# A change to a kernel

A Trainium2 kernel in Tile. Each change is traced through the code before it is run; then its result is given, and at the end why.

## The inputs

From the reference program:

~~~python
D_MODEL = 1024
BATCH = 1
SEQ = 512
DEPTH = 2
GRID_W = 64
CTX_LEN = 256
N_EVEN = (DEPTH + 1) // 2
N_ODD = DEPTH // 2
EPS = 1e-6
NEG_INF = -1e30
N_MOD = 6
ROPE_THETA = 10000.0
ROT_AXIS = 32
A_HEADS = 4
A_HD = 64
A_VD = 2 * A_HD
A_QK = A_HEADS * 2 * A_HD
A_V = A_HEADS * A_VD
Q_BLOCK = 128
B_HEADS = 4
B_DK = 128
B_DV = 128
B_W = B_HEADS * B_DV
B_CONV = 4
B_CHUNK = 64
C_WIDTH = 512
C_BLOCKS = 8
C_BD = C_WIDTH // C_BLOCKS
C_CONV = 4
C_POW = 8.0
D_HEADS = 8
D_KV = 2
D_GROUP = D_HEADS // D_KV
D_HD = 64
WINDOW = 128
D_BLOCK = 128
FFN = 2816
FFN_CONV = 3
EVEN_SPLIT = (A_QK, A_QK, A_V, 3 * B_W, B_W, 2 * B_HEADS, 2 * B_HEADS)
EVEN_IN = sum(EVEN_SPLIT)
EVEN_OUT = A_V + B_W
ODD_SPLIT = (C_WIDTH, C_WIDTH, D_HEADS * D_HD, D_KV * D_HD, D_KV * D_HD)
ODD_IN = sum(ODD_SPLIT)
ODD_OUT = C_WIDTH + D_HEADS * D_HD
kernel_name = 'hybrid_diffusion_prefix_backbone'
~~~

The reference program's inputs, by name, type and shape:

~~~text
x: float32 [1, 512, 1024]
c: float32 [1, 1024]
ctx: float32 [1, 256, 1024]
c_ctx: float32 [1024]
w_ada: float32 [2, 1024, 6144]
b_ada: float32 [2, 6144]
norm_mix: float32 [2, 1024]
norm_ffn: float32 [2, 1024]
ffn_w_up: float32 [2, 1024, 5632]
ffn_conv: float32 [2, 3, 5632]
ffn_w_down: float32 [2, 2816, 1024]
final_norm: float32 [1024]
ev_w_in: float32 [1, 1024, 3600]
ev_w_out: float32 [1, 1024, 1024]
diff_lambda: float32 [1, 4, 64]
diff_subln: float32 [1, 128]
gdn_conv: float32 [1, 4, 1536]
gdn_a_log: float32 [1, 2, 4]
gdn_dt_bias: float32 [1, 2, 4]
gdn_norm: float32 [1, 128]
od_w_in: float32 [1, 1024, 1792]
od_w_out: float32 [1, 1024, 1024]
lru_conv: float32 [1, 4, 512]
lru_conv_b: float32 [1, 512]
lru_wa: float32 [1, 2, 8, 64, 64]
lru_ba: float32 [1, 2, 512]
lru_wx: float32 [1, 2, 8, 64, 64]
lru_bx: float32 [1, 2, 512]
lru_lambda: float32 [1, 2, 512]
swa_sink: float32 [1, 8]
~~~

## The kernel

This version passes the check below. Parts that the changes do not touch are left out, as marked.

~~~python
import math
from contextlib import ExitStack, contextmanager
import numpy as np
import concourse.bass as bass
import concourse.tile as tile
from concourse import mybir
F32 = mybir.dt.float32
F32R = mybir.dt.float32r
BF16 = mybir.dt.bfloat16
AF = mybir.ActivationFunctionType
ALU = mybir.AluOpType
AX = mybir.AxisListType
PSUM = bass.MemoryType.PSUM
DRAM = bass.MemoryType.DRAM
P = 128
D = 1024
KT = D // P
NC = 256
NL = 512
T = NC + NL
NCH = T // P
FFN = 2816
NH = FFN // P
EPS = 1e-6
NEG = -1e30
BIG = 1024
C0 = NC
L0C = 2 * NC
_SM = {}
_NSM = 0
def _reg(name, n):
    global _NSM
    _SM[name] = (_NSM, n)
    _NSM += n
# ... lines 35 to 40 left out
_CN = {}
_NCN = 0
def _regc(name, n):
    global _NCN
    _CN[name] = (_NCN, n)
    _NCN += n
# ... lines 47 to 49 left out
def _consts():
    c = np.zeros((P, _NCN), np.float32)
    def put(n, v):
        o, w = _CN[n]
        c[:, o:o + w] = v
# ... lines 55 to 68 left out
    col = np.tile(np.arange(64, dtype=np.float32), NL // 64)
# ... lines 70 to 87 left out
SEGS0 = ((NC, T), (0, NC))
SEGS1 = ((NC, NC + 256), (NC + 256, T))
HALVES = ((0, T // 2), (T // 2, T))
def _mt(w, cols):
    n = len(cols) // P
    a = np.asarray(w)[:, cols]
    k = a.shape[0] // P
    return np.ascontiguousarray(a.reshape(k, P, n, P).transpose(2, 1, 0, 3))
def _fm(v):
    v = np.asarray(v).reshape(-1, P)
    return v.T
# ... lines 99 to 103 left out
    sm = np.zeros((P, _NSM), np.float32)
    def put(n, v):
        o, w = _SM[n]
        sm[:, o:o + w] = v
# ... lines 108 to 145 left out
    rows = np.concatenate([r(512)] + [np.concatenate([r(512 + h * 64, 512 + h * 64 + 64),
                                                      r(512 + (4 + h) * 64, 512 + (4 + h) * 64 + 64)]) for h in range(4)])
# ... lines 148 to 162 left out
    def __init__(self, t):
        self.t = t
    def __getitem__(self, i):
        return self.t[i[0], i[1].start - NC:i[1].stop - NC]
class Norm:
    def __init__(self, k, xs, alloc, small=0):
        self.small = small
        self.k, self.nc, self.xs, self.alloc = k, k.nc, xs, alloc
        self.acc = alloc([P, T], F32, "acc")
        self.r = k.slot([P, T], F32, "rstd", k.sp)
    def add(self, m, seg=(0, T)):
        nc, a = self.nc, slice(*seg)
        if m == 0:
            nc.scalar.activation(self.acc[:, a], self.xs[0][:, a], AF.Square)
            return
        self.sq = self.alloc([P, T], F32, "sq")
        nc.scalar.activation(self.sq[:, a], self.xs[m][:, a], AF.Square)
        if m < KT - 1:
            nc.vector.tensor_tensor(self.acc[:, a], self.acc[:, a], self.sq[:, a], op=ALU.add)
    def finish(self, ps, seg=(0, T), sq=None):
        sq = sq or self.sq
        if self.small:
            nc, k, (a, b) = self.nc, self.k, seg
            n = (b - a) // P
            st = k.small(n, "st")
            for i in range(n):
                t = slice(a + i * P, a + i * P + P)
                nc.tensor.matmul(ps[:, i:i + 1], self.acc[:, t], k.c("ones")[:, 0:1], start=True, stop=False)
                nc.tensor.matmul(ps[:, i:i + 1], sq[:, t], k.c("ones")[:, 0:1], start=False, stop=True)
            nc.scalar.activation(st, ps[:, 0:n], AF.Sqrt, bias=k.c("eps"), scale=1.0 / D)
            nc.vector.reciprocal(st, st)
            for i in range(n):
                o = 256 + a + i * P
                nc.tensor.matmul(ps[:, o:o + P], st[:, i:i + 1].to_broadcast([P, P]), k.c("ident"), start=True, stop=True)
            nc.scalar.activation(self.r[:, a:b], ps[:, 256 + a:256 + b], AF.Copy)
        else:
            nc, (a, b) = self.nc, seg
            for i, j in ((NC, T), (0, NC)):
                i, j = max(i, a), min(j, b)
                if i < j:
                    nc.tensor.matmul(ps[:, 256 + i:256 + j], self.k.c("ones"), self.acc[:, i:j], start=True, stop=False)
                    nc.tensor.matmul(ps[:, 256 + i:256 + j], self.k.c("ones"), sq[:, i:j], start=False, stop=True)
            self.k.rstd_from(ps[:, 256 + a:256 + b], b - a, 1.0 / D, self.r[:, a:b])
        return self.r
class K:
    def __init__(self, ctx, tc, ap, out, dbg=None):
# ... lines 209 to 217 left out
        self.cp = ctx.enter_context(tc.tile_pool(name="cp", bufs=1))
        self.wr = ctx.enter_context(tc.tile_pool(name="wr", bufs=WRAW))
        self.sp = ctx.enter_context(tc.tile_pool(name="sp", bufs=SLOTS))
        self.whl = ctx.enter_context(tc.tile_pool(name="whl", bufs=WHL))
        self.cur = self.sp
        self.smt = self.cp.tile([P, _NSM], F32, name="smt")
        self.cst = self.cp.tile([P, _NCN], F32, name="cst")
        nc.sync.dma_start(self.smt, ap["sm"])
        nc.scalar.dma_start(self.cst, ap["cst"])
    def nm(self, s):
        self.n += 1
        return f"{s}_{self.n}"
    def sm(self, name, i=None, n=1):
        o, w = _SM[name]
        return self.smt[:, o:o + w] if i is None else self.smt[:, o + i:o + i + n]
    def c(self, name):
        o, w = _CN[name]
        return self.cst[:, o:o + w]
    def slot(self, shape, dt=F32, nm="s", pool=None, **kw):
        return (pool or self.cur).tile(shape, dt, tag="s", name=self.nm(nm), **kw)
    @contextmanager
    def slots(self, nm, n):
        with self.tc.tile_pool(name=nm, bufs=n, reuse_waits="tile") as p:
            old, self.cur = self.cur, p
            yield p
            self.cur = old
    def small(self, n, nm="t"):
        return self.cp.tile([P, n], F32, name=self.nm(nm))
    def big(self, nm="big", tag="big"):
        return self.pp.tile([P, BIG], F32, tag=tag, bufs=self.pcfg[tag], name=self.nm(nm))
    def sml(self, nm="sml", tag="sml"):
        return self.pp.tile([P, 512], F32, tag=tag, bufs=self.pcfg[tag], name=self.nm(nm))
    def acc(self, nm, tag="big", halves=False):
        o = P if halves else 256
        return self.big(nm, tag)[:, o:o + T]
    def gs(self, nm="gs"):
        return self.sml(nm, "gs")
    @contextmanager
    def psum(self, nm, **cfg):
        with self.tc.tile_pool(name=nm, bufs=1, space=PSUM, reuse_waits="tile") as pp:
            old = getattr(self, "pp", None), getattr(self, "pcfg", None)
            self.pp, self.pcfg = pp, cfg
            yield
            self.pp, self.pcfg = old
    @contextmanager
    def third(self):
        with self.tc.tile_pool(name=self.nm("whx"), bufs=2, reuse_waits="tile") as self.whx:
            yield
        self.whx = None
    def dump(self, name, t):
        if name in self.dbg:
            self.nc.sync.dma_start(self.dbg[name], t)
    def wload(self, src, nk, w=P):
        nc = self.nc
        raw = self.wr.tile([P, nk, w], F32, tag="raw", bufs=WRAW, name=self.nm("raw"))
        nc.sync.dma_start(raw, src)
        step = 4 * P // w if w >= P else nk
        his, los = [], []
        for a in range(0, nk, step):
            b = min(a + step, nk)
            self.nw += 1
            pool, n = (self.whx, 2) if self.whx and self.nw % 6 >= 4 else (self.whl, WHL)
            hi = pool.tile([P, b - a, w], F32R, tag="hi", bufs=n, name=self.nm("hi"))
            lo = pool.tile([P, b - a, w], F32R, tag="lo", bufs=n, name=self.nm("lo"))
            nc.scalar.activation(hi, raw[:, a:b], AF.Copy)
            eng = nc.gpsimd if self.lopool and self.nw % self.lopool == 0 else nc.vector
            eng.tensor_tensor(lo, raw[:, a:b], hi.bitcast(F32), op=ALU.subtract)
            his += [hi[:, i, :] for i in range(b - a)]
            los += [lo[:, i, :] for i in range(b - a)]
        return his, los
    def mm3(self, W, xs, segs):
        nc = self.nc
        hi, lo = W
        last = len(xs) - 1
        for n, (xh, xl) in enumerate(xs):
            for ps, a, b in segs:
                nc.tensor.matmul(ps, hi[n], xh[:, a:b], start=n == 0, stop=False)
                nc.tensor.matmul(ps, hi[n], xl[:, a:b], start=False, stop=False)
            for ps, a, b in segs:
                nc.tensor.matmul(ps, lo[n], xh[:, a:b], start=False, stop=n == last)
    def mm3_joint(self, Ws, pss, xs, segs):
        nc = self.nc
        last = len(xs) - 1
        for a, b in segs:
            for n, (xh, xl) in enumerate(xs):
                for (hi, lo), ps in zip(Ws, pss):
                    o = ps[:, a:b]
                    nc.tensor.matmul(o, hi[n], xh[:, a:b], start=n == 0, stop=False)
                    nc.tensor.matmul(o, lo[n], xh[:, a:b], start=False, stop=False)
                    nc.tensor.matmul(o, hi[n], xl[:, a:b], start=False, stop=n == last)
    def proj_joint(self, srcs, u, segs, nm="pj", tag="big"):
        Ws = [self.wload(src, KT) for src in srcs]
        pss = [self.acc(nm, tag) for _ in srcs]
        self.mm3_joint(Ws, pss, u, segs)
        return pss
    def segs(self, ps, lat=True, cx=True):
        if lat and cx:
            return [(ps[:, a:b], a, b) for a, b in HALVES]
        return [(ps[:, a:b], a, b) for a, b in (((NC, T),) if lat else ()) + (((0, NC),) if cx else ())]
    def split(self, y, w=T, pool=None, hpool=None, hp=0, **kw):
        nc = self.nc
        h = self.slot([P, T], F32R, "h", pool or hpool, **kw)
        l = self.slot([P, T], F32R, "l", pool, **kw)
        a = T - w
        if hp:
            nc.gpsimd.tensor_copy(h[:, a:T], y)
        else:
            nc.scalar.activation(h[:, a:T], y, AF.Copy)
        nc.vector.tensor_tensor(l[:, a:T], y, h[:, a:T].bitcast(F32), op=ALU.subtract)
        return h, l
    def rstd_from(self, ps_ap, w, scale, out, lnbias=None):
        nc = self.nc
        nc.scalar.activation(out, ps_ap, AF.Ln, bias=self.c("eps"), scale=scale)
        if lnbias is None:
            nc.scalar.activation(out, out, AF.Exp, scale=-0.5)
        else:
            nc.scalar.activation(out, out, AF.Exp, scale=-0.5, bias=lnbias)
        return out
    def modulate(self, xs, A, B, r, segs=SEGS0, us=None, vp=None, mp=()):
        nc = self.nc
        for a, b in segs:
            st = 0 if a >= NC else 1
            for kt in range(KT):
                h, l = us[kt][0][:, a:b], us[kt][1][:, a:b]
                if vp is None:
                    v = self.slot([P, b - a], F32, "v")
                else:
                    v = vp.tile([P, NL], F32, tag="v", name=self.nm("v"), bufs=NV)[:, 0:b - a]
                Ak, Bk = A[st][:, kt:kt + 1], B[st][:, kt:kt + 1]
                if kt in mp:
                    nc.gpsimd.tensor_tensor(v, xs[kt][:, a:b], r[:, a:b], op=ALU.mult)
                    nc.scalar.activation(v, v, AF.Identity, bias=Bk, scale=Ak)
                    nc.scalar.activation(h, v, AF.Copy)
                    nc.gpsimd.tensor_tensor(l, v, h.bitcast(F32), op=ALU.subtract)
                    continue
                nc.vector.scalar_tensor_tensor(v, xs[kt][:, a:b], Ak, r[:, a:b], op0=ALU.mult, op1=ALU.mult)
                nc.scalar.activation(h, v, AF.Identity, bias=Bk)
                nc.vector.scalar_tensor_tensor(l, v, Bk, h.bitcast(F32), op0=ALU.add, op1=ALU.subtract)
        return us
    def useg(self, pool):
        return [(self.slot([P, T], F32R, "uh", pool), self.slot([P, T], F32R, "ul", pool)) for _ in range(KT)]
    def conv(self, ps, taps, pl, y, lat_only=False, bias=None, main=None):
        nc = self.nc
        k = len(taps)
        m = pl if main is None else main
        a0 = NC if lat_only else 0
        if bias is None:
            nc.scalar.activation(y[:, a0:T], ps[:, a0:T], AF.Copy, scale=taps[m])
        else:
            nc.scalar.activation(y[:, a0:T], ps[:, a0:T], AF.Identity, scale=taps[m], bias=bias)
        regs = ((NC, T),) if lat_only else ((0, NC), (NC, T))
        for i in range(k):
# ... lines 370 to 372 left out
            for a, b in regs:
                o0, o1 = max(a, a - s), min(b, b - s)
                nc.vector.scalar_tensor_tensor(y[:, o0:o1], ps[:, o0 + s:o1 + s], taps[i], y[:, o0:o1],
                                               op0=ALU.mult, op1=ALU.add)
    def log1p_exp_neg_abs(self, x, n, nm):
        nc = self.nc
        t = self.slot([P, 4, n], F32, nm)
        e, z, z2, q = (t[:, i, :] for i in range(4))
        nc.vector.tensor_scalar(e, x, -1.0, None, op0=ALU.mult)
        nc.vector.tensor_tensor(e, e, x, op=ALU.min)
        nc.scalar.activation(e, e, AF.Exp)
        nc.vector.tensor_scalar(q, e, 2.0, None, op0=ALU.add)
        nc.vector.reciprocal(q, q)
        nc.vector.tensor_tensor(z, e, q, op=ALU.mult)
        nc.vector.tensor_tensor(z2, z, z, op=ALU.mult)
        nc.vector.tensor_scalar(q, z2, 2.0 / 15.0, 2.0 / 13.0, op0=ALU.mult, op1=ALU.add)
        for cf in (2.0 / 11.0, 2.0 / 9.0, 2.0 / 7.0, 2.0 / 5.0, 2.0 / 3.0, 2.0):
            nc.vector.tensor_tensor(q, q, z2, op=ALU.mult)
            nc.vector.tensor_scalar(q, q, cf, None, op0=ALU.add)
        nc.vector.tensor_tensor(q, q, z, op=ALU.mult)
        return q
    def softplus(self, x, n, nm):
        nc = self.nc
        q = self.log1p_exp_neg_abs(x, n, nm)
        nc.vector.scalar_tensor_tensor(q, x, 0.0, q, op0=ALU.max, op1=ALU.add)
        return q
    def ada_init(self):
        nc = self.nc
        self.sv = self.small(16, "sv")
        nc.scalar.activation(self.sv, self.sm("c"), AF.Tanh, scale=0.5)
        nc.vector.scalar_tensor_tensor(self.sv, self.sv, 1.0, self.sm("c"), op0=ALU.add, op1=ALU.mult)
        nc.vector.tensor_scalar(self.sv, self.sv, 0.5, None, op0=ALU.mult)
        nl = self.small(8, "nl")
        nc.vector.tensor_scalar(nl, self.sm("llam"), -1.0, None, op0=ALU.mult)
        sp = self.softplus(nl, 8, "spl")
        self.Aneg = self.small(8, "Aneg")
        nc.vector.tensor_scalar(self.Aneg, sp, -4.0, None, op0=ALU.mult)
        self.Apos = self.small(8, "Apos")
        nc.vector.tensor_scalar(self.Apos, sp, 4.0, None, op0=ALU.mult)
        self.hb = self.small(16, "hb")
        o0 = _SM["lba"][0]
        nc.vector.tensor_scalar(self.hb, self.smt[:, o0:o0 + 16], 0.5, None, op0=ALU.mult)
        self.mod = [[self.small(48, f"mod{l}{s}") for s in range(2)] for l in range(2)]
    def ada0(self, j, tag="sml"):
        nc = self.nc
        ps = self.sml("adaps", tag)
        for half in range(4):
            raw = self.adp.tile([P, 2, 512], F32, tag="raw", bufs=NAD, name=self.nm("adaw"))
            nc.sync.dma_start(raw, self.ap["ada0"][j][:, half * 2:half * 2 + 2, :])
            for k in range(2):
                kt = half * 2 + k
                nc.tensor.matmul(ps[0:2, :], self.sv[:, 2 * kt:2 * kt + 2], raw[:, k, :], start=kt == 0, stop=kt == KT - 1)
        rows = self.cp.tile([2, 512], F32, tag="rows", name=self.nm("rows"), bufs=1)
        nc.scalar.activation(rows, ps[0:2, :], AF.Copy)
        p2 = ps
        for f in range(4):
            nc.tensor.matmul(p2[:, 2 * f:2 * f + 2], rows[:, f * P:(f + 1) * P], self.c("ident")[0:2, 0:2], start=True, stop=True)
        v = p2[:, 0:8].rearrange("p (f s) -> p s f", s=2)
        for s in range(2):
            nc.vector.tensor_tensor(self.mod[0][s][:, 4 * j:4 * j + 4], v[:, s, :], self.sm("b_ada0", 4 * j, 4), op=ALU.add)
    def srow_init(self, pool, silu=True):
        nc = self.nc
        t = pool.tile([P, 3, D], F32, tag="srow", name=self.nm("srow"), bufs=1)
        self.srow, self.junk = t[:, 0:2, :], t[:, 2, :]
        nc.sync.dma_start(self.srow.rearrange("p s d -> p (s d)"), self.ap["crow"].to_broadcast([P, 2 * D]))
        if silu:
            nc.scalar.activation(self.srow, self.srow, AF.Silu)
        else:
            for s in range(2):
                nc.scalar.activation(self.junk, self.srow[:, s, :], AF.Tanh, scale=0.5)
                nc.vector.tensor_scalar(self.srow[:, s, :], self.srow[:, s, :], 0.5, None, op0=ALU.mult)
                nc.vector.scalar_tensor_tensor(self.srow[:, s, :], self.junk, 1.0, self.srow[:, s, :], op0=ALU.add, op1=ALU.mult)
    def ada_vec(self, src, l, j, streams, pool, raw=None):
        nc = self.nc
        raw = raw or self.wr.tile([P, D], F32, tag="raw", bufs=WRAW, name=self.nm("ada1w"))
        self.aq.dma_start(raw, src)
        junk = self.junk
        col = lambda s: self.mod[l][s][:, j:j + 1]
        if pool:
            nc.gpsimd.tensor_tensor(junk, raw, self.srow[:, 0, :], op=ALU.mult)
            nc.scalar.activation(junk, junk, AF.Copy, accum_out=col(0))
        elif streams == 2:
            nc.vector.scalar_tensor_tensor(junk, raw, 1.0, self.srow[:, 0, :], op0=ALU.mult, op1=ALU.mult, accum_out=col(0))
        if streams == 2 or not pool:
            i = streams - 1
            nc.vector.scalar_tensor_tensor(raw, raw, 1.0, self.srow[:, i, :], op0=ALU.mult, op1=ALU.mult, accum_out=col(i))
    def ada0_next(self, n):
        for _ in range(n):
            j = self.a0next
            self.ada_vec(self.ap["ada0t"][j - 16], 0, j, 2, True)
            self.a0next += 1
    def ada_bias(self, l, j0, j1, streams=2):
        for s in range(streams):
            m = self.mod[l][s][:, j0:j1]
            self.nc.vector.tensor_tensor(m, m, self.sm(f"b_ada{l}", j0, j1 - j0), op=ALU.add)
    def AB(self, l, m, g, streams=2):
        nc = self.nc
        A, B = [], []
        for s in range(streams):
            a = self.small(8, "A")
            nc.vector.scalar_tensor_tensor(a, self.mod[l][s][:, 8 * (m + 1):8 * (m + 2)], 1.0, self.sm(g), op0=ALU.add, op1=ALU.mult)
            A.append(a)
            B.append(self.mod[l][s][:, 8 * m:8 * (m + 1)])
        return A, B
    def loadx(self, pool=None, eng=None):
        xs = []
        for kt in range(KT):
            x = self.slot([P, T], F32, "x", pool)
            (eng or self.nc.sync).dma_start(x, self.ap["xT"][:, kt, :])
            xs.append(x)
        return xs
    def resid(self, xs, m, ps, segs, l, mi):
        nc = self.nc
        for a, b in segs:
            nc.vector.scalar_tensor_tensor(xs[m][:, a:b], ps[:, a:b],
                                           self.mod[l][0 if a >= NC else 1][:, 8 * mi + m:8 * mi + m + 1],
                                           xs[m][:, a:b], op0=ALU.mult, op1=ALU.add)
    def headnorm(self, os, nrm, gain, extra=None):
# ... lines 491 to 501 left out
        for i, o in enumerate(os):
            nc.vector.scalar_tensor_tensor(o, o, gain, nrm[:, i, :], op0=ALU.mult, op1=ALU.mult)
            if extra is not None:
                nc.gpsimd.tensor_tensor(o, o, extra[i], op=ALU.mult)
    def lam_prep(self):
        nc = self.nc
        s1 = self.small(1, "s1")
        s2 = self.small(1, "s2")
        jk = self.slot([P, 64], F32, "jk")
        lv = self.sm("lamv")
        nc.vector.scalar_tensor_tensor(jk, lv[:, 0:64], 1.0, lv[:, 64:128], op0=ALU.mult, op1=ALU.mult, accum_out=s1)
        nc.vector.scalar_tensor_tensor(jk, lv[:, 128:192], 1.0, lv[:, 192:256], op0=ALU.mult, op1=ALU.mult, accum_out=s2)
        nc.scalar.activation(s1, s1, AF.Exp)
        nc.scalar.activation(s2, s2, AF.Exp)
        self.nlam = self.small(1, "nlam")
        nc.vector.tensor_tensor(self.nlam, s2, s1, op=ALU.subtract)
        lam_init = 0.8 - 0.6 * math.exp(0.0)
        nc.vector.tensor_scalar(self.nlam, self.nlam, -lam_init, None, op0=ALU.add)
        self.sg = self.small(1, "sg")
        nc.vector.tensor_scalar(self.sg, self.sm("subln"), 1.0 - lam_init, None, op0=ALU.mult)
    def attn_head(self, h, qk, Vh, o, pool, ae):
        nc = self.nc
        ident = self.c("ident")
        for (t0, nt, k1) in ((2, 2, T), (4, 2, T), (0, 2, NC)):
            nkt = k1 // P
            wts = [pool.tile([P, 3, 256], F32, tag="wT", name=self.nm("wT"), bufs=NWT) for _ in range((nkt + 2) // 3)]
            for qi in range(nt):
                qt = t0 + qi
                es = []
                st = pool.tile([P, 6], F32, tag="st", name=self.nm("st"), bufs=8)
                for m in range(2):
# ... lines 533 to 540 left out
                    e = ae.tile([P, T], F32, tag="e", name=self.nm("e"), bufs=NE)
# ... lines 542 to 546 left out
                for g in range(0, nkt, 3):
                    gn = min(3, nkt - g)
                    pt = self.sml("pT")
                    for j in range(gn):
                        nc.tensor.transpose(pt[:, j * P:j * P + P], es[0][:, (g + j) * P:(g + j + 1) * P], ident)
                    nc.scalar.activation(wts[g // 3][:, 0:gn, qi * P:qi * P + P],
                                         pt[:, 0:gn * P].rearrange("p (a b) -> p a b", a=gn), AF.Copy)
            po = self.sml("pav")
            for kt in range(nkt):
                nc.tensor.matmul(po[:, 0:nt * P], Vh[:, kt * P:kt * P + P], wts[kt // 3][:, kt % 3, 0:nt * P],
                                 start=kt == 0, stop=kt == nkt - 1)
            nc.scalar.activation(o[:, t0 * P:(t0 + nt) * P], po[:, 0:nt * P], AF.Copy)
    def gdn_scalars(self, ps):
        nc = self.nc
        ab = self.slot([16, T], F32, "ab")
        nc.vector.tensor_copy(ab, ps[0:16, :])
        pt = self.gs("abT")
        for c in range(NCH):
            nc.tensor.transpose(pt[:, 16 * c:16 * c + 16], ab[:, c * P:c * P + P], self.c("ident")[0:16, 0:16])
        v = pt[:, 0:96].rearrange("p (c s m) -> p s c m", s=2, m=8)
        t = self.slot([P, 2, 48], F32, "raw")
        a, b = t[:, 0, :], t[:, 1, :]
        m = "p (c m) -> p c m"
        b3, a3 = b.rearrange(m, m=8), a.rearrange(m, m=8)
        nc.vector.tensor_scalar(b3, v[:, 0], -1.0, None, op0=ALU.mult)
        for c in range(NCH):
            nc.vector.tensor_tensor(a3[:, c], v[:, 1, c], self.sm("dtb"), op=ALU.add)
        spb = self.softplus(b, 48, "spb")
        g = self.softplus(a, 48, "spg")
        ea = self.small(8, "ea")
        nc.scalar.activation(ea, self.sm("alog"), AF.Exp)
        g3 = g.rearrange(m, m=8)
        for c in range(NCH):
            nc.vector.scalar_tensor_tensor(g3[:, c], g3[:, c], -1.0, ea, op0=ALU.mult, op1=ALU.mult)
        pg = self.gs("G")
        nc.tensor.matmul(pg[:, 0:48], self.c("trif"), g, start=True, stop=True)
        nc.tensor.matmul(pg[:, 48:96], self.c("trir"), g, start=True, stop=True)
        nc.tensor.matmul(pg[:, 96:144], self.c("ones"), g, start=True, stop=True)
        nc.tensor.matmul(pg[:, 144:192], self.c("jrev"), spb, start=True, stop=True)
        G = self.small(48, "Gt")
        G3 = G.rearrange(m, m=8)
        for d in range(2):
            nc.vector.tensor_copy(G3[:, :, 4 * d:4 * d + 4], pg[:, 48 * d:48 * d + 48].rearrange(m, m=8)[:, :, 4 * d:4 * d + 4])
        nc.vector.tensor_copy(spb.rearrange(m, m=8)[:, :, 4:8], pg[:, 144:192].rearrange(m, m=8)[:, :, 4:8])
        self.gl = self.small(48, "gl")
        nc.scalar.activation(self.gl, pg[:, 96:144], AF.Exp)
        self.kds = self.small(48, "kds")
        nc.vector.tensor_tensor(self.kds, pg[:, 96:144], G, op=ALU.subtract)
        nc.vector.tensor_tensor(self.kds, self.kds, spb, op=ALU.subtract)
        nc.scalar.activation(self.kds, self.kds, AF.Exp)
        self.neg = self.small(48, "neg")
        nc.scalar.activation(self.neg, G, AF.Exp)
        nc.vector.tensor_scalar(self.neg, self.neg, -1.0, None, op0=ALU.mult)
        self.Gb = self.small(48, "Gb")
        nc.vector.tensor_tensor(self.Gb, G, spb, op=ALU.add)
        self.nGb = self.small(48, "nGb")
        nc.vector.tensor_scalar(self.nGb, self.Gb, -1.0, None, op0=ALU.mult)
        pr = self.gs("GT")
        nc.tensor.transpose(pr[0:48, 0:P], G, self.c("ident"))
        gt = self.slot([48, P], F32, "GT")
        nc.vector.tensor_copy(gt, pr[0:48, 0:P])
        self.gdr = self.dp.tile([48, P], F32, name="gdr")
        nc.sync.dma_start(self.gdr, gt)
    def col(self, t, n):
        d, h = n // 4, n % 4
        i = 8 * self.cs[d] + 4 * d + h
        return t[:, i:i + 1]
    def grow(self, dst):
        for d in range(2):
            i = 8 * self.cs[d] + 4 * d
            self.nc.sync.dma_start(dst[:, 4 * d:4 * d + 4, :], self.gdr[i:i + 4, :].unsqueeze(0).to_broadcast([P, 4, P]))
    def chunk(self, d):
        c = self.cs[d]
        return slice(c * P, c * P + P)
    def loc(self, t, d):
        v = t[:, :, self.chunk(d)]
        return v if d == 0 else v[:, :, ::-1]
    def gdn_init(self):
        nc, gp = self.nc, self.gp
        self.S = [gp.tile([P, 4, P], F32, name=f"S{d}") for d in range(2)]
        self.XT = gp.tile([P, 8, P], F32, name="XT")
        self.X64 = gp.tile([64, 8, 64], F32, name="X64")
        nc.gpsimd.memset(self.XT.rearrange("p n t -> p (n t)"), 0.0)
        nc.gpsimd.memset(self.X64.rearrange("p n t -> p (n t)"), 0.0)
        self.LTo = gp.tile([P, 8, 32], F32, name="LTo")
        nc.gpsimd.memset(self.LTo.rearrange("p n t -> p (n t)"), 0.0)
    def gdn_prep(self, s):
        nc, gp = self.nc, self.gp
        self.cs = (s, (1, 0, 5, 4, 3, 2)[s])
        qT, kT = self.qT, self.kT
        A = gp.tile([P, 8, P], F32, tag="A", name=self.nm("A"), bufs=2)
        self.grow(A)
        kr = gp.tile([P, 4, P], F32, tag="kr", name=self.nm("kr"), bufs=2)
        nc.scalar.activation(kr, self.loc(kT, 1), AF.Copy)
        kk = lambda n: kT[:, n, self.chunk(0)] if n < 4 else kr[:, n - 4, :]
        nc.gpsimd.tensor_tensor(A, A, self.c("mbf").unsqueeze(1).to_broadcast([P, 8, P]), op=ALU.add)
        for n in range(8):
            nc.scalar.activation(A[:, n, :], A[:, n, :], AF.Exp, bias=self.col(self.nGb, n))
        LT = gp.tile([P, 8, P], F32, tag="LT", name=self.nm("LT"), bufs=2)
        fl = lambda t: t.rearrange("p h t -> p (h t)")
        for d in range(2):
            pk = self.gs("kk")
            for h in range(4):
                nc.tensor.matmul(pk[:, h * P:h * P + P], kk(4 * d + h), kk(4 * d + h), start=True, stop=True)
            nc.vector.scalar_tensor_tensor(fl(LT[:, 4 * d:4 * d + 4, :]), pk, -1.0, fl(A[:, 4 * d:4 * d + 4, :]), op0=ALU.mult, op1=ALU.mult)
        LTd = gp.tile([P, 8, 32], F32, tag="LTd", name=self.nm("LTd"), bufs=1)
        blk = lambda b: slice(32 * b, 32 * b + 32)
        for b in range(4):
            nc.scalar.activation(LTd[blk(b)], LT[blk(b), :, blk(b)], AF.Copy)
        for d in range(2):
            pq = self.gs("qk")
            ql = self.loc(qT, d)
            for h in range(4):
                nc.tensor.matmul(pq[:, h * P:h * P + P], kk(4 * d + h), ql[:, h, :], start=True, stop=True)
            Ad = A[:, 4 * d:4 * d + 4, :]
            nc.vector.tensor_tensor(fl(Ad), pq, fl(Ad), op=ALU.mult)
        self.U[s] = (self.cs, A, kr, LT)
        self.Ll[s] = LTd
    def gdn_inv(self, s):
        nc, gp = self.nc, self.gp
# ... lines 667 to 669 left out
        Ll = gp.tile([P, 1056], F32, tag="Ll", name=self.nm("Ll"), bufs=1)
# ... lines 671 to 673 left out
        Xl = gp.tile([P, 288], F32, tag="Xl", name=self.nm("Xl"), bufs=1)
        nc.gpsimd.tensor_copy(Xl[:, 0:256], self.c("xinit"))
        pr = gp.tile([P, 2, 4, 16], F32, tag="pr", name=self.nm("pr"), bufs=1)
        X = Xl.rearrange("p (s x) -> p s x", s=2)[:, :, 0:128].rearrange("p s (a j) -> p s a j", j=32)
        L = Ll.rearrange("p (s x) -> p s x", s=2)
# ... lines 679 to 683 left out
        Xd = gp.tile([P, 8, 32], F32, tag="Xd", name=self.nm("Xd"), bufs=2)
        nc.vector.transpose(Xd.rearrange("p n (a g) -> p a n g", g=4), Xl[:, 0:256].rearrange("p (a b) -> p a b", b=32))
        XTd = gp.tile([P, 8, 32], F32, tag="XTd", name=self.nm("XTd"), bufs=2)
        nc.vector.transpose(XTd, Xd)
        blk = lambda b: slice(32 * b, 32 * b + 32)
        py = self.gs("lv0")
        py3 = py[:, 0:128].rearrange("p (n i) -> p n i", i=16)
        po3 = py[:, 128:256].rearrange("p (n i) -> p n i", i=16)
        Y0 = gp.tile([P, 8, 16], F32, tag="Y0", name=self.nm("Y0"), bufs=1)
# ... lines 693 to 702 left out
    def gdn_merge(self, s):
        nc, gp = self.nc, self.gp
# ... lines 705 to 713 left out
        Y = gp.tile([P, 8, 32], F32, tag="Y", name=self.nm("Y"), bufs=1)
# ... lines 715 to 731 left out
        lo, hi = slice(0, 64), slice(64, 128)
        pc = self.gs("lv2")
        pc3 = pc.rearrange("p (n i) -> p n i", i=64)
        Y2 = gp.tile([P, 8, 64], F32, tag="Y2", name=self.nm("Y2"), bufs=1)
# ... lines 736 to 743 left out
    def gdn_step(self, s):
        nc, gp = self.nc, self.gp
        self.cs, A, kr = self.U.pop(s)[:3]
        v = gp.tile([P, 2, 512], F32, tag="v", name=self.nm("v"), bufs=1)
        first, last = s == 0, s == NCH - 1
        kT, S = self.kT, self.S
# ... lines 750 to 752 left out
        B = gp.tile([P, 8, P], F32, tag="B", name=self.nm("B"), bufs=1)
        kd = gp.tile([P, 8, P], F32, tag="kd", name=self.nm("kd"), bufs=1)
# ... lines 755 to 768 left out
                    nc.tensor.transpose(ptk[:, hs(h)], kk(4 * d + h), self.c("ident"))
# ... lines 770 to 780 left out
        for d in range(2):
# ... lines 782 to 784 left out
            vn[d] = gp.tile([P, 4, P], F32, tag="vn", name=self.nm("vn"), bufs=2)
# ... lines 786 to 809 left out
    def proj(self, src, u, lat=True, cx=True, nm="pj", tag="big", segs=None):
        W = self.wload(src, KT)
        ps = self.acc(nm, tag, segs is None and lat and cx)
        self.mm3(W, u, self.segs(ps, lat, cx) if segs is None else [(ps[:, a:b], a, b) for a, b in segs])
        return ps
    def tanh_silu2(self, y, out=None):
        nc = self.nc
        th = self.slot([P, T], F32, "th")
        nc.scalar.activation(th, y, AF.Tanh, scale=0.5)
        nc.vector.scalar_tensor_tensor(y if out is None else out, th, 1.0, y, op0=ALU.add, op1=ALU.mult)
    def gdn_proj(self, j, u, silu=True):
        nc = self.nc
        gconv = self.sm("gconv")
        ps = self.proj(self.ap["w0"][j], u)
        y = self.slot([P, T], F32, "cv")
        self.conv(ps, [gconv[:, 4 * j + i:4 * j + i + 1] for i in range(4)], 2, y)
        if silu:
            nc.scalar.activation(y, y, AF.Silu)
        else:
            self.tanh_silu2(y)
        return y
    def gdn_qk(self, j0, dst, lnb, u):
        nc = self.nc
        ys = []
        for h in range(4):
            y = self.gdn_proj(j0 + h, u)
            ys.append(y)
            sq = self.slot([P, T], F32, "lsq")
            nc.scalar.activation(sq, y, AF.Square)
            for a, b in ((NC, T), (0, NC)):
                ps = self.gs("l2")
                nc.tensor.matmul(ps[:, 0:b - a], self.c("ones"), sq[:, a:b], start=True, stop=True)
                nc.vector.tensor_copy(dst[:, h, a:b], ps[:, 0:b - a])
        f = dst.rearrange("p h t -> p (h t)")
        self.rstd_from(f, 4 * T, 1.0, f, lnbias=lnb)
        for h in range(4):
            (nc.gpsimd if h % 2 else nc.vector).tensor_tensor(dst[:, h, :], ys[h], dst[:, h, :], op=ALU.mult)
    def gdn_v(self, h, u):
        nc = self.nc
        y = self.gdn_proj(8 + h, u, False)
        for g in range(2):
            pt = self.sml("vT")
            for i in range(3):
                c = 3 * g + i
                nc.tensor.transpose(pt[:, i * P:i * P + P], y[:, c * P:c * P + P], self.c("ident"))
            if g == 0:
                o = self.slot([P, NCH, P], F32, "vst")
            nc.scalar.activation(o[:, 3 * g:3 * g + 3, :], pt[:, 0:384].rearrange("p (a b) -> p a b", a=3), AF.Copy, scale=0.5)
        nc.sync.dma_start(self.vdr[:, :, h * P:h * P + P].rearrange("c t d -> t c d"), o)
    def rope(self, q, tmp, off=NC, eng=None):
        nc = self.nc
        lat = q[:, off:off + NL]
        nc.vector.stream_shuffle(tmp, lat, mask=[i + 16 if i < 16 else i - 16 for i in range(32)])
        (eng or nc.gpsimd).tensor_tensor(tmp, tmp, self.c("sin"), op=ALU.mult)
        nc.vector.tensor_tensor(lat, lat, self.c("cos"), op=ALU.mult)
        nc.vector.tensor_tensor(lat, lat, tmp, op=ALU.add)
    def halves(self, x, st, l, moves):
        nc = self.nc
        rows = (slice(0, 64), slice(64, P))
        for i, (me, other) in enumerate((rows, rows[::-1])):
            nc.scalar.activation(st[i][me], x[me], AF.Copy)
            lo = l[i] if isinstance(l, list) else l
            HE[i](nc).tensor_tensor(lo[me], x[me], st[i][me].bitcast(F32), op=ALU.subtract)
            dst, src = moves[i]
            HQ(nc).dma_start(dst[other], src[me])
    def attn_qk(self, i, u):
        nc = self.nc
        ps = self.proj(self.ap["w0"][12 + i], u)
        l = self.slot([P, T], F32R, "aq")
        t = l.bitcast(F32)
        nc.scalar.activation(t, ps, AF.Copy, scale=0.125 if i < 4 else 1.0)
        h = self.slot([P, T], F32R, "ah")
        self.rope(t, h.bitcast(F32)[:, 0:NL])
        nc.scalar.activation(h, t, AF.Copy)
        nc.gpsimd.tensor_tensor(l, t, h.bitcast(F32), op=ALU.subtract)
        nc.sync.dma_start(self.qdr[i, 0], h.bitcast(F32))
        nc.sync.dma_start(self.qdr[i, 1], t)
    def attn_load(self, h, at):
        nc = self.nc
        up, dn = slice(0, 64), slice(64, P)
        q, k = self.qdr[h], self.qdr[4 + h]
        r = []
        for half in (up, dn):
            for src in (((q, 0), (q, 1)), ((k, 0), (k, 0)), ((k, 1), (k, 1))):
                t = at.tile([P, T], F32R, tag="qk", name=self.nm("qk"), bufs=NQK)
                for o, (d, i) in zip((up, dn), src):
                    nc.gpsimd.dma_start(t[o], d[i, half])
                r.append(t)
        return r
    def attn_v(self, h, u):
        nc = self.nc
        ps = self.proj(self.ap["w0v"][h], u)
# ... lines 902 to 904 left out
        for g in range(2):
            pt = self.sml("vT")
            for i in range(3):
                c = 3 * g + i
                nc.tensor.transpose(pt[:, i * P:i * P + P], t[:, c * P:c * P + P], self.c("ident"))
            nc.scalar.activation(vh[:, 384 * g:384 * g + 384], pt[:, 0:384], AF.Copy)
        return vh
    def ynorm(self, os, gain, at, pool, extra=None, **kw):
        nrm = at.tile([P, 2, T], F32, tag="nrm", name=self.nm("nrm"), bufs=1)
        self.headnorm(os, nrm, gain, extra)
        return [self.split(o, pool=pool, **kw) for o in os]
    def layer0_mixer(self):
        nc, tc = self.nc, self.tc
        w0 = self.ap["w0"]
        with ExitStack() as es:
            self.dp = es.enter_context(tc.tile_pool(name="dram", bufs=1, space=DRAM))
            self.vdr = self.dp.tile([NCH, P, 512], F32, name="vdr")
            self.qdr = self.dp.tile([8, 2, P, T], F32, name="qdr")
            ga = es.enter_context(tc.tile_pool(name="ga", bufs=1, reuse_waits="tile"))
            with self.psum("ps0", big=2, sml=PSML, gs=4 - PSML):
                with self.slots("p1", 20), tc.tile_pool(name="adp", bufs=NAD, reuse_waits="tile") as self.adp:
                    xs = self.loadx(eng=nc.scalar)
                    for j in ADO[0]:
                        self.ada0(j, "gs")
                    nb = Norm(self, xs, self.slot, NS[0])
                    for m in range(KT):
                        nb.add(m)
                    r = nb.finish(self.big("rms"))
                    for j in ADO[1]:
                        self.ada0(j, "gs")
                    A, B = self.AB(0, 0, "nm0")
                    u = self.modulate(xs, A, B, r, us=self.useg(self.sp), mp=MPOOL[0])
                with tc.tile_pool(name="gp", bufs=1, reuse_waits="tile") as self.gp:
                    self.qT = self.gp.tile([P, 4, T], F32, name="qT")
                    self.kT = self.gp.tile([P, 4, T], F32, name="kT")
                    self.lam_prep()
                    self.srow_init(ga, False)
                    self.a0next = 16
                    self.gdn_qk(4, self.kT, None, u)
                    psab = self.acc("ab", halves=True)
                    self.mm3(self.wload(self.ap["w0ab"], KT, 16), u, [(psab[0:16, a:b], a, b) for a, b in HALVES])
                    self.gdn_scalars(psab)
                    self.gdn_qk(0, self.qT, self.c("lnq"), u)
                    self.gdn_init()
                    self.U, self.Ll, self.seen = {}, {}, set()
                    self.gdn_prep(0)
                    self.gdn_prep(1)
# ... lines 952 to 954 left out
                    for j in range(16, 40):
                        raw = self.gp.tile([P, D], F32, tag=("v", "B", "kd")[j % 3], name=self.nm("adaw"), bufs=1)
                        self.ada_vec(self.ap["ada0t"][j - 16], 0, j, 2, True, raw)
                    self.a0next = 40
                    self.ada_bias(0, 16, 40)
                    self.O = ga.tile([P, 4, T], F32, tag="srow", name="O", bufs=1)
# ... lines 961 to 970 left out
                    V = [self.attn_v(h, u) for h in range(4)]
            with self.psum("ps1", big=3, sml=2), tc.tile_pool(name="at", bufs=1, reuse_waits="tile") as at, \
                    tc.tile_pool(name="ae", bufs=1, reuse_waits="tile") as ae:
                oa = []
                yt = lambda tag, n, pool=at: pool.tile([P, T], F32, tag=tag, name=self.nm(tag), bufs=n)
                yt2 = lambda tag: at.tile([P, 2, T], F32, tag=tag, name=self.nm(tag), bufs=1)
                hg = self.small(1, "hg")
                nc.vector.tensor_scalar(hg, self.sm("gnorm"), 0.5, None, op0=ALU.mult)
                for h in range(4):
                    qk = self.attn_load(h, at)
# ... lines 981 to 999 left out
                def out0(m, seg):
                    ps = self.proj(self.ap["w0o"][m], ya, nm="wo", segs=[seg])
                    self.resid(xs, m, ps, [seg], l=0, mi=2)
                r = self.passes(SEGS0, nb, out0, DF[0])
        return xs, r
    def passes(self, segs, nb, step, df, tag="big"):
        wait = None
        for seg in segs:
            for m in range(KT):
                step(m, seg)
                nb.add(m, seg)
                if wait and m == df:
                    nb.finish(self.big("rms", tag), *wait)
                    wait = None
# ... lines 1014 to 1018 left out
    def ffn(self, l, xs, r, lat_only):
        with self.psum(f"psf{l}", big=4), ExitStack() as self.ctx2:
            return self.ffn_body(l, xs, r, lat_only)
    def ffn_body(self, l, xs, r, lat_only):
        nc = self.nc
        A, B = self.AB(l, 3, f"nf{l}", streams=1 if lat_only else 2)
        sg = SEGS1 if lat_only else SEGS0
        vp = self.ctx2.enter_context(self.tc.tile_pool(name=f"vp{l}", bufs=1, reuse_waits="tile"))
        if lat_only:
            up = self.ctx2.enter_context(self.tc.tile_pool(name="u1", bufs=1, reuse_waits="tile"))
            us = [tuple(Lat(up.tile([P, NL], F32R, name=f"u1{i}{kt}")) for i in range(2)) for kt in range(KT)]
        else:
            us = self.useg(self.ctx2.enter_context(self.tc.tile_pool(name="u0", bufs=2 * KT, reuse_waits="tile")))
        self.cur = self.ctx2.enter_context(self.tc.tile_pool(name=f"sf{l}", bufs=SFF, reuse_waits="tile"))
# ... lines 1033 to 1037 left out
        def down(gi, hs, m, segs):
            g0, gn = starts[gi], groups[gi]
            W = self.wload(self.ap[f"wd{l}"][m][:, g0:g0 + gn, :], gn)
            ps = self.acc("dn", halves=segs is SEGS0)
            self.mm3(W, hs, [(ps[:, a:b], a, b) for a, b in (HALVES if segs is SEGS0 else segs)])
            self.resid(xs, m, ps, segs, l, 5)
        if lat_only:
            self.ctx2.enter_context(self.third())
        self.fp = self.ctx2.enter_context(self.tc.tile_pool(name=f"fp{l}", bufs=1))
# ... lines 1047 to 1049 left out
        for gi, gn in enumerate(groups):
            hs = []
            for j in range(starts[gi], starts[gi] + gn):
# ... lines 1053 to 1056 left out
                for part in range(2):
                    ps = pss[part] if j == 0 else self.proj(srcs[part], u, True, not lat_only)
                    y = self.fp.tile([P, T], F32, tag="y", name=self.nm("y"), bufs=NY)
# ... lines 1060 to 1080 left out
    def layer1_mixer(self, xs, r):
        with self.slots("sl1", SL1) as self.ul1, self.psum("psl1", pj=2, sc=1, pt=1, po=1):
            return self.layer1_body(xs, r)
    def lru(self, ct, u):
        nc, lp = self.nc, self.lp
        lw = lp.tile([P, 4, P], F32, tag="lw", name=self.nm("lw"), bufs=2)
        nc.sync.dma_start(lw, self.ap["lw"][ct])
        lc = self.sm("lconv")
        ps = self.proj(self.ap["w1"][ct], u, tag="pj")
        xc = self.slot([P, T], F32, "xc")
        self.conv(ps, [lc[:, 4 * ct + i:4 * ct + i + 1] for i in range(4)], 2, xc, bias=self.sm("lconvb", ct))
        ps = self.proj(self.ap["w1"][10 + ct], u, cx=False, tag="pj")
# ... lines 1093 to 1104 left out
        zz = self.lp.tile([P, 2, T], F32, tag="lz", name=self.nm("lz"), bufs=1)
# ... lines 1106 to 1140 left out
    def swa_block(self, i, qs, kk, V):
        nc, lp = self.nc, self.lp
        kst, kl = kk
        lo, hi = max(i - 1, 0), min(i + 2, 4)
# ... lines 1145 to 1148 left out
        rs = lp.tile([P, 2, 8], F32, tag="rs1", name=self.nm("rs1"), bufs=2)
        for kv in range(2):
            ks = slice(64 * kv, 64 * kv + 64)
            for g in range(4):
# ... lines 1153 to 1165 left out
                st = lp.tile([P, 1], F32, tag="st1", name=self.nm("st1"), bufs=8)
                nc.vector.reduce_max(st[:, 0:1], ps[:, 256:257 + nk], axis=AX.X, negate=True)
                e = lp.tile([P, 641], F32, tag="e1", name=self.nm("e1"), bufs=2)
                nc.scalar.activation(e[:, 0:nk + 1], ps[:, 256:257 + nk], AF.Exp, bias=st[:, 0:1], accum_out=rs[:, 0, 2 * g + kv:2 * g + kv + 1])
                pT = lp.tile([P, 5, P], F32, tag="pT1", name=self.nm("pT1"), bufs=NPT)
# ... lines 1171 to 1174 left out
                        nc.tensor.transpose(pt[:, j * P:j * P + P], e[:, (g0 + j) * P:(g0 + j + 1) * P], self.c("ident"))
# ... lines 1176 to 1181 left out
        ot = lp.tile([P, 8, 64], F32, tag="ot1", name=self.nm("ot1"), bufs=1)
        nc.vector.tensor_tensor(ot, po.rearrange("p (a b) -> p a b", a=8), rs[:, 1, :].unsqueeze(2).to_broadcast([P, 8, 64]), op=ALU.mult)
        pt = self.sml("oT1", "pt")
        of = ot.rearrange("p a b -> p (a b)")
        for g in range(4):
            nc.tensor.transpose(pt[:, g * P:g * P + P], of[:, g * P:g * P + P], self.c("ident"))
# ... lines 1188 to 1191 left out
    def out1(self, xs, m, k, ys, segs):
        W = self.wload(self.ap["w1o"][m][:, k:k + 4, :], 4)
        ps = self.acc("wo1", "pj")
        self.mm3(W, ys, [(ps[:, a:b], a, b) for a, b in segs])
        self.resid(xs, m, ps, segs, l=1, mi=2)
    def layer1_body(self, xs, r):
        nc, tc = self.nc, self.tc
        A, B = self.AB(1, 0, "nm1")
        self.cur = self.sp
        w1 = self.ap["w1"]
        with tc.tile_pool(name="l1", bufs=1, reuse_waits="tile") as lp:
            self.lp = lp
            self.mk = lp.tile([P, 3, P], BF16, name="mk")
# ... lines 1205 to 1207 left out
            V = self.slot([P, NCH, P], F32, "V1")
# ... lines 1209 to 1223 left out
                    nc.tensor.transpose(pt[:, i * P:i * P + P], vT[:, c * P:c * P + P], self.c("ident"))
                nc.scalar.activation(V[:, 3 * g:3 * g + 3, :], pt[:, 0:384].rearrange("p (a b) -> p a b", a=3), AF.Copy)
            qs = [lp.tile([P, 4, NL], F32R, name=f"q1{i}") for i in range(2)]
# ... lines 1227 to 1246 left out
    def run(self):
# ... lines 1248 to 1250 left out
        xs, r = self.layer0_mixer()
# ... lines 1252 to 1258 left out
        r = self.ffn(1, xs, r, True)
        self.cur = self.sp
        for a, b in SEGS1:
            for kt in range(KT):
                y = self.slot([P, 256], F32, "fo")
                if kt in FPOOL:
                    nc.gpsimd.tensor_tensor(y, xs[kt][:, a:b], r[:, a:b], op=ALU.mult)
                    nc.scalar.activation(y, y, AF.Copy, scale=self.sm("fin", kt))
                else:
                    nc.vector.scalar_tensor_tensor(y, xs[kt][:, a:b], self.sm("fin", kt), r[:, a:b], op0=ALU.mult, op1=ALU.mult)
                nc.sync.dma_start(self.out[:, kt, a - NC:b - NC], y)
SLOTS = 22
NV = 2
AD0 = 1
AD1 = 7
OH = 0
GATES = ((0, 1), (2, 3), (), ())
NQK = 8
NE = 5
NWT = 3
ADS = 2
DF = (-1, -1, 1, 2)
LO = (0, 0)
QO = (0, 1, 2, 3)
RE = (1, 1)
HE = (lambda nc: nc.vector, lambda nc: nc.vector)
HQ = lambda nc: nc.gpsimd
NAD = 6
ADO = ((), (2, 3, 0, 1))
YS = ((0, 1, 2, 3), ())
FPOOL = (2, 5, 7)
NPT = 3
NS = (0, 0, 0, 1, 1)
PSML = 1
LOPOOL = 3
SFF = 7
SL1 = 17
NY = 4
WRAW = 3
WHL = 4
MPOOL = ((2, 5), (2, 5), (2, 5), (2, 5))
def build(tc, ap, out, dbg=None):
    with ExitStack() as ctx:
        K(ctx, tc, ap, out, dbg).run()
def kernel(**inputs):
    import concourse.bacc as _bacc
    from concourse.bass_utils import run_bass_kernel_spmd as _run
    arrays = {f"in_{k}": v for k, v in pack(inputs).items()}
    nc = _bacc.Bacc("TRN2", target_bir_lowering=False, num_devices=1)
    ap = {k[3:]: nc.dram_tensor(k, v.shape, mybir.dt.from_np(v.dtype), kind="ExternalInput").ap() for k, v in arrays.items()}
    out = nc.dram_tensor("out_0_dram", (P, KT, NL), F32, kind="ExternalOutput").ap()
    with tile.TileContext(nc) as tc:
        build(tc, ap, out)
    r = _run(nc, [arrays], core_ids=[0])
    got = np.asarray(r.results[0]["out_0_dram"])
    return np.ascontiguousarray(got.transpose(2, 1, 0).reshape(1, NL, D))
~~~

## The check

Each version is built for the chip and then run in the instruction-level simulator with its race detector on. The run must end, and the outputs must be finite and agree with the reference within bounds. A version can fail by a data race, a semaphore race, a deadlock, NaN or inf, wrong values, a read of memory that it has not written, or a refusal by the build. The simulator fills memory that was never written with NaN and refuses most reads of bytes that still belong to an earlier tile. Tile gives a tile its slot at its first write; tiles of one tag take their slots in the order in which the code first writes them, while other ready work may be reordered; a deadlock over slots is found when the kernel is built. The race detector takes semaphore waits and drains, with what follows from them, as order. Queue order serves between TensorE's matmuls and transposes, except in the row-tile case below; on another engine it does not order a compute instruction's write after an earlier compute instruction's read, whatever the distance. It also counts as data races, when nothing orders them, two engines on one PSUM bank and 32-partition quadrant, reads included; two matmuls from different row tiles of one tiling mode into one bank and quadrant; and two Pool instructions in which different Q7 cores both read or both write the same 16 partitions, the cores being counted from each operand's start partition. A wait on an engine's compute instruction covers its earlier compute instructions. Most reads of SBUF or PSUM bytes last written under another tensor's name are refused, padding included.

## Change 1, to the kernel above

~~~diff
--- before.py
+++ after.py
@@ -333,11 +333,11 @@
         else:
             nc.scalar.activation(out, out, AF.Exp, scale=-0.5, bias=lnbias)
         return out
-    def modulate(self, xs, A, B, r, segs=SEGS0, us=None, vp=None, mp=()):
+    def modulate(self, xs, A, B, r, segs=SEGS0, us=None, vp=None, mp=(), kts=range(KT)):
         nc = self.nc
         for a, b in segs:
             st = 0 if a >= NC else 1
-            for kt in range(KT):
+            for kt in kts:
                 h, l = us[kt][0][:, a:b], us[kt][1][:, a:b]
                 if vp is None:
                     v = self.slot([P, b - a], F32, "v")
@@ -421,13 +421,10 @@
             nc.sync.dma_start(raw, self.ap["ada0"][j][:, half * 2:half * 2 + 2, :])
             for k in range(2):
                 kt = half * 2 + k
-                nc.tensor.matmul(ps[0:2, :], self.sv[:, 2 * kt:2 * kt + 2], raw[:, k, :], start=kt == 0, stop=kt == KT - 1)
-        rows = self.cp.tile([2, 512], F32, tag="rows", name=self.nm("rows"), bufs=1)
-        nc.scalar.activation(rows, ps[0:2, :], AF.Copy)
-        p2 = ps
-        for f in range(4):
-            nc.tensor.matmul(p2[:, 2 * f:2 * f + 2], rows[:, f * P:(f + 1) * P], self.c("ident")[0:2, 0:2], start=True, stop=True)
-        v = p2[:, 0:8].rearrange("p (f s) -> p s f", s=2)
+                for f in range(4):
+                    nc.tensor.matmul(ps[:, 2 * f:2 * f + 2], raw[:, k, f * P:f * P + P], self.sv[:, 2 * kt:2 * kt + 2],
+                                     start=kt == 0 and f == 0, stop=kt == KT - 1 and f == 3, skip_group_check=True)
+        v = ps[:, 0:8].rearrange("p (f s) -> p s f", s=2)
         for s in range(2):
             nc.vector.tensor_tensor(self.mod[0][s][:, 4 * j:4 * j + 4], v[:, s, :], self.sm("b_ada0", 4 * j, 4), op=ALU.add)
     def srow_init(self, pool, silu=True):
@@ -465,12 +462,13 @@
         for s in range(streams):
             m = self.mod[l][s][:, j0:j1]
             self.nc.vector.tensor_tensor(m, m, self.sm(f"b_ada{l}", j0, j1 - j0), op=ALU.add)
-    def AB(self, l, m, g, streams=2):
+    def AB(self, l, m, g, streams=2, part=None):
         nc = self.nc
         A, B = [], []
         for s in range(streams):
             a = self.small(8, "A")
-            nc.vector.scalar_tensor_tensor(a, self.mod[l][s][:, 8 * (m + 1):8 * (m + 2)], 1.0, self.sm(g), op0=ALU.add, op1=ALU.mult)
+            k = slice(0, 8) if part is None else slice(4 * part, 4 * part + 4)
+            nc.vector.scalar_tensor_tensor(a[:, k], self.mod[l][s][:, 8 * (m + 1):8 * (m + 2)][:, k], 1.0, self.sm(g)[:, k], op0=ALU.add, op1=ALU.mult)
             A.append(a)
             B.append(self.mod[l][s][:, 8 * m:8 * (m + 1)])
         return A, B
@@ -578,6 +576,10 @@
         g3 = g.rearrange(m, m=8)
         for c in range(NCH):
             nc.vector.scalar_tensor_tensor(g3[:, c], g3[:, c], -1.0, ea, op0=ALU.mult, op1=ALU.mult)
+        return g, spb
+    def gdn_decay(self, g, spb):
+        nc = self.nc
+        m = "p (c m) -> p c m"
         pg = self.gs("G")
         nc.tensor.matmul(pg[:, 0:48], self.c("trif"), g, start=True, stop=True)
         nc.tensor.matmul(pg[:, 48:96], self.c("trir"), g, start=True, stop=True)
@@ -932,19 +934,21 @@
                     r = nb.finish(self.big("rms"))
                     for j in ADO[1]:
                         self.ada0(j, "gs")
-                    A, B = self.AB(0, 0, "nm0")
-                    u = self.modulate(xs, A, B, r, us=self.useg(self.sp), mp=MPOOL[0])
+                    u = self.useg(self.sp)
+                    for i in range(2):
+                        self.modulate(xs, *self.AB(0, 0, "nm0", part=i), r, us=u, mp=MPOOL[0], kts=range(4 * i, 4 * i + 4))
                 with tc.tile_pool(name="gp", bufs=1, reuse_waits="tile") as self.gp:
                     self.qT = self.gp.tile([P, 4, T], F32, name="qT")
                     self.kT = self.gp.tile([P, 4, T], F32, name="kT")
                     self.lam_prep()
+                    self.gdn_qk(4, self.kT, None, u)
                     self.srow_init(ga, False)
                     self.a0next = 16
-                    self.gdn_qk(4, self.kT, None, u)
                     psab = self.acc("ab", halves=True)
                     self.mm3(self.wload(self.ap["w0ab"], KT, 16), u, [(psab[0:16, a:b], a, b) for a, b in HALVES])
-                    self.gdn_scalars(psab)
+                    dec = self.gdn_scalars(psab)
                     self.gdn_qk(0, self.qT, self.c("lnq"), u)
+                    self.gdn_decay(*dec)
                     self.gdn_init()
                     self.U, self.Ll, self.seen = {}, {}, set()
                     self.gdn_prep(0)
@@ -1284,7 +1288,7 @@
 HE = (lambda nc: nc.vector, lambda nc: nc.vector)
 HQ = lambda nc: nc.gpsimd
 NAD = 6
-ADO = ((), (2, 3, 0, 1))
+ADO = ((), (2, 0, 3, 1))
 YS = ((0, 1, 2, 3), ())
 FPOOL = (2, 5, 7)
 NPT = 3
~~~

### Trace

1. The diff, in order.
- `modulate`: new argument `kts`, so a call covers part of the eight k-tiles.
- `ada0`: 8 wide matmuls, the `rows` copy and 4 small transposing matmuls become 32 matmuls with `raw` stationary [128,128] and `sv` moving [128,2], into `ps[:, 0:8]`, one `gs` bank.
- `AB`: `part` selects columns 0:4 or 4:8 of `a`, of `mod` and of the gain.
- `gdn_scalars`: ends early and returns `g, spb`, while `gdn_decay(g, spb)` holds the remainder (`gs` tiles G and GT, an `sp` slot for `gt`, the DRAM tile `gdr`).
- `layer0_mixer`: modulate runs in two halves; `srow_init` comes after `gdn_qk(4, ...)`; `gdn_decay` comes after `gdn_qk(0, ...)`.
- `ADO`: the order becomes 2, 0, 3, 1.

2. `ada0`, bits and layout. Only kt=0, f=0 has `start`. It clears the bits of the whole bank over the four quadrants it writes, and sets columns 0:2. At kt=0, f=1, 2, 3 columns 2:4, 4:6, 6:8 find clear bits and overwrite; from kt=1 to kt=7 all four groups add. This is the one-start idiom with disjoint columns that the Trainium skill's PSUM page gives for groups sharing a bank. Output partition i of group f is sum over k of raw[k, f*128+i] * sv[k, s], which equals the old transposed row. Both operands are fp32 in SBUF, contraction 128, output in PSUM: legal. The view `p (f s) -> p s f` reads exactly columns 0:8, all written. The removed `rows` tile took its own copy and the 4 small transposing matmuls with it; the VectorE read still depends on the matmuls through `ps`.

3. Does a half of modulate read a scale that is not yet written? For m=0, B comes from mod columns 0:8 and A from 8:16. Block j writes columns 4j:4j+4, so j=2 gives 8:12, j=0 gives 0:4, j=3 gives 12:16, j=1 gives 4:8. Part 0 writes `a[:, 0:4]` from mod 8:12, and kt=0..3 reads `A[:, 0..3]` and B columns 0..3. Part 1 writes a fresh `a[:, 4:8]`, and kt=4..7 reads only those. All four blocks are traced before either half. The unwritten half of each `a` has no reader. `MPOOL[0]` = (2, 5) puts one GpSimd tile in each half, on SBUF operands only.

4. `srow_init` moved. `self.srow` and `self.junk` are first used by `ada_vec`, whose printed call stands after `gdn_prep(1)`. `gdn_qk(4)` uses neither. `ga` holds tag `srow` and `O` takes it later, as before. Lines 952 to 954 are left out but lie later than `srow_init`. Nothing fails here.

5. Who writes gdn_decay's products before their readers? `gl`, `kds`, `neg`, `nGb`, `gdr` are read from `gdn_prep` on, and `gdn_prep(0)` follows `gdn_decay`. The local `m` is redefined in `gdn_decay`. The names resolve.

6. Question: `g` and `spb` now live across `gdn_qk(0)`; do the slots of `sp` suffice? `slot` uses `tag="s"` in the current pool, and on leaving `slots("p1", 20)` `self.cur` returns to the pool set before, `sp` by `__init__`'s `self.cur = self.sp`. `SLOTS = 22`. `u = self.useg(self.sp)` takes 16, and they stay live because `gdn_qk`, `gdn_v` and `attn_v(h, u)` read them later. `r` frees after modulate and `jk` after `lam_prep`.
 `softplus` returns `q`, a view of the four-row tile from `log1p_exp_neg_abs`; `spb` and `g` therefore hold one slot each: 18. `ab` and `raw` free once their readers finish inside `gdn_scalars`.

7. `gdn_qk(0)` by hand on top of 18. Each h takes `y` ("cv") and `sq` ("lsq"); `silu=True`, so there is no "th".
- h=0: y0, sq0 makes 20; sq0 frees after the two "l2" matmuls, leaving 19.
- h=1: y1, sq1 reach 21, back to 20.
- h=2: y2, sq2 reach 22, back to 21.
- h=3: y3 makes 22, full. sq3 would be the 23rd.
 The earlier order had 16 + 4 + 1 = 21 at this point, which fits.

8. What can free a slot for sq3? The y tiles are released by `tensor_tensor(dst[:, h, :], ys[h], dst[:, h, :])`, which follows `rstd_from(f, 4 * T, ...)` over all of `dst`, including `dst[:, 3]`. That part is copied from the "l2" tiles of h=3, whose matmuls read sq3. So no y frees first. The u tiles have later readers.

9. Could the scheduler run gdn_decay early and release `g` or `spb`? The last reader of `g` is the `ones` matmul into `pg`; `spb`'s last reader is the `Gb` add, also behind `pg`. `pg = self.gs("G")` carries tag `gs`, the tag of the "l2" tiles (`ps = self.gs("l2")`). Tiles of one tag are first written in code order, so G's first write comes after the first write of both "l2" tiles of h=3. Those are the matmuls reading sq3. Three `gs` buffers (4 - PSML) do not alter that order. Nor does a different schedule: every release of `g` or `spb` passes through G.

10. The ring is closed: sq3's first write needs a slot of tag `s`; the only ones that could free are `g`/`spb`; they need G's matmuls; G must follow l2 of h=3; l2 of h=3 needs sq3. Before the change, G and GT were written ahead of `gdn_qk(0)`, so `g` and `spb` were gone by then.

11. Could one of the 22 be counted wrongly? The first `gdn_qk(4)` needs 16 + 5 = 21, and its y and sq slots are freed after its final multiplies, which depend on nothing later. `ab`, `raw` free on VectorE and TensorE work already traced. Even with every transient tile gone the demand is 16 + 2 + 4 + 1 = 23 against 22. Left-out lines of `run` could only matter by choosing another current pool; nothing printed does so before the mixer.

12. Weighing. The ada0 rewrite, the split modulate and the moved srow show no fault. The slot cycle does not depend on timing and is met while the scheduler places slots, before any simulation. The forecast is a deadlock over slots, found by the build.

Verdict before the run: it deadlocks (chance of passing: 4 in 100).

### Result

The version deadlocked.

~~~text
DeadlockException: Deadlock detected!
Tile Xl_310_2081 (needed by I-2082, InstTensorCopy from kernel.py::677) is waiting for a slot of tag 'Xl' of pool 'gp' (bufs=1); all of that tag's slots are held by Xl_207_1337.
Tile lsq_178_1195 (needed by I-1196, InstActivation from kernel.py::840) is waiting for a slot of tag 's' of pool 'sp' (bufs=22); all of that tag's slots are held by cv_147_958, cv_157_1034, cv_167_1110, cv_177_1186, spb_138_845, spg_139_868, uh_49_344, uh_51_346, uh_53_348, uh_55_350, uh_57_352, uh_59_354, uh_61_356, uh_63_358, ul_50_345, ul_52_347, ul_54_349, ul_56_351, ul_58_353, ul_60_355, ul_62_357, ul_64_359.
Tile pj_240_1617 (needed by I-1618, InstMatmult from kernel.py::294) is waiting for a slot of tag 'big' of pool 'ps0' (bufs=2); all of that tag's slots are held by pj_218_1453, pj_229_1535.
Tile raw_498_3813 (needed by I-3814, InstDMACopy from kernel.py::273) is waiting for a slot of tag 'raw' of pool 'wr' (bufs=3); all of that tag's slots are held by raw_474_3603, raw_482_3673, raw_490_3743.
Tile kr_302_2036 (needed by I-2037, InstActivation from kernel.py::642) is waiting for a slot of tag 'kr' of pool 'gp' (bufs=2); all of that tag's slots are held by kr_191_1248, kr_199_1292.
Tile hi_475_3605 (needed by I-3607, InstActivation from kernel.py::282) is waiting for a slot of tag 'hi' of pool 'whl' (bufs=4); all of that tag's slots are held by hi_236_1609, hi_238_1613, hi_247_1691, hi_249_1695.
If the tiles on a line above must be live at the same time, raise bufs= for their tag or give some of them another tag.
  line 1314, in kernel: with tile.TileContext(nc) as tc:
~~~

## Trying a fix

Steps 7 to 10 found this: `lsq_178` is sq3, and the 22 slots of tag `s` are held by sixteen `uh`/`ul`, four `cv`, `spb_138` and `spg_139`. The repair tried keeps the two softplus results outside `sp` while `gdn_decay` stays late.

~~~diff
--- before.py
+++ after.py
@@ -395,6 +395,7 @@
         nc = self.nc
         q = self.log1p_exp_neg_abs(x, n, nm)
-        nc.vector.scalar_tensor_tensor(q, x, 0.0, q, op0=ALU.max, op1=ALU.add)
-        return q
+        o = self.small(n, nm)[:, 0:n]
+        nc.vector.scalar_tensor_tensor(o, x, 0.0, q, op0=ALU.max, op1=ALU.add)
+        return o
     def ada_init(self):
         nc = self.nc
~~~

Both four-row tiles now free at the final softplus write, so `gdn_qk(0)` peaks at 16 + 4 + 1 = 21 of 22 slots. The results take 2 * 48 * 4 = 384 bytes per partition of `cp`, plus 32 for `ada_init`, against 2048 that the removed `rows` tile gave back. Padding and the extra `A` tiles should still fit. What remains is a fault in the rewritten `ada0` or the later `srow_init` that the deadlock hid. Chance of passing: 88 in 100.

The patched version passed the check.

The run confirms that the slot cycle is gone and that the `cp` tiles fit; no second fault appeared in `ada0` or the later `srow_init`. It reports no slot peak, so 21 rests on the code, and the patched version was not run on a chip. The patch cures the fault for the check and keeps the whole change. It gives up a little `cp` space, also for the result in `ada_init`, held for the whole kernel.

## Why change 1 failed

The rule that decides the case is the check's stated one: tiles of one tag are first written in the order in which the code writes them. It puts the first write of `pg` behind head 3's `l2` tiles, so a slot whose release waits for `pg` cannot serve head 3's `lsq`. In the earlier kernel the readers of `g` and `spb` stood before `gdn_qk(0)`, so both slots could free first.

On a chip. The build stops while the instructions are being ordered, so no program exists and nothing reaches a chip.

The trace in hindsight. The forecast was right. Steps 7 to 10 decided it, and the recount against the code and the holders in the message agrees. The message confirms step 6's account of which tiles remain live: no `ab`, `raw`, `jk` or `rstd` tile is among the holders. It does not name the G link of step 9, which rests on the check's order rule. Step 11's reliance on the unseen part of `run` is settled, since the waiting tile is in pool `sp`. The other edits cleared in steps 2 to 5 stand in the patched version too, which passed.

To carry over. When a change moves the last reader of a pooled tile past another phase, count that phase's peak slots in the same pool with the tile still held, and check whether the late reader is itself ordered behind the phase by a shared tag.
